# A change to a kernel

A Trainium2 kernel in raw Bass. Each change is traced through the code before it is run; then its result is given, and at the end why.

## The inputs

From the reference program:

~~~python
D_MODEL = 1024
BATCH = 1
SEQ = 256
DEPTH = 2
CHUNK = 64
PLE_DIM = 256
N_MIXERS = 2
N_LAYERS_A = (DEPTH + 1) // 2
N_LAYERS_B = DEPTH // 2
EPS = 1e-6
GMLP_BLOCK = 128
GMLP_DIM = 2 * D_MODEL
GMLP_GROUPS = 8
GMLP_GROUP_DIM = GMLP_DIM // GMLP_GROUPS
MLSTM_INNER = 2 * D_MODEL
MLSTM_HEADS = 8
MLSTM_HEAD_DIM = MLSTM_INNER // MLSTM_HEADS
MLSTM_CONV = 4
QKV_BLOCK = 4
QKV_NBLK = MLSTM_INNER // QKV_BLOCK
D_FF = 2816
N_EXPERTS = 8
TOP_K = 2
kernel_name = 'hybrid_gmlp_mlstm_moe_streaming'
~~~

The reference program's inputs, by name, type and shape:

~~~text
x: float32 [1, 256, 1024]
p: float32 [2, 1, 256, 256]
norm_mix: float32 [2, 1024]
norm_ffn: float32 [2, 1024]
norm_ple: float32 [2, 1024]
norm_final: float32 [1024]
ga_w_in: float32 [1, 1024, 4096]
ga_ln_g: float32 [1, 2048]
ga_ln_b: float32 [1, 2048]
ga_w_s: float32 [1, 8, 128, 128]
ga_b_s: float32 [1, 8, 128]
ga_w_out: float32 [1, 2048, 1024]
mb_w_in: float32 [1, 1024, 4096]
mb_conv_w: float32 [1, 4, 2048]
mb_conv_b: float32 [1, 2048]
mb_wq: float32 [1, 512, 4, 4]
mb_wk: float32 [1, 512, 4, 4]
mb_wv: float32 [1, 512, 4, 4]
mb_w_gate: float32 [1, 6144, 16]
mb_b_gate: float32 [1, 16]
mb_norm_g: float32 [1, 2048]
mb_skip: float32 [1, 2048]
mb_w_out: float32 [1, 2048, 1024]
fd_w_gate: float32 [1, 1024, 2816]
fd_w_up: float32 [1, 1024, 2816]
fd_w_down: float32 [1, 2816, 1024]
fe_router: float32 [1, 1024, 8]
fe_w_gate: float32 [1, 8, 1024, 2816]
fe_w_up: float32 [1, 8, 1024, 2816]
fe_w_down: float32 [1, 8, 2816, 1024]
ple_w_proj: float32 [2, 256, 1024]
ple_w_gate: float32 [2, 1024, 1024]
~~~

## The kernel

This version passes the check below. Parts that the changes do not touch are left out, as marked.

~~~python
from contextlib import ExitStack
import concourse.bass as bass
from concourse import mybir
F32 = mybir.dt.float32
F32R = mybir.dt.float32r
I32 = mybir.dt.int32
ALU = mybir.AluOpType
ACT = mybir.ActivationFunctionType
AX = mybir.AxisListType
P = 128
EPS = 1e-6
BIG = 3.0e38
# ... lines 13 to 23 left out
def build(nc, A, out):
    _, T, D = A["x"].shape
    NT = T // P
    KD = D // P
# ... lines 28 to 31 left out
    KG = GD // P
    H = A["mb_w_gate"].shape[-1] // 2
# ... lines 34 to 36 left out
    CONV = A["mb_conv_w"].shape[1]
    NBLK = A["mb_wq"].shape[1]
    QB = A["mb_wq"].shape[2]
    E = A["fe_router"].shape[-1]
    F = A["fd_w_gate"].shape[-1]
    FB = 256
    NB = F // FB
    CW = 512
# ... lines 45 to 47 left out
    FU = len(ffn_order)
    units = []
    in_order = [4, 5, 6, 7, 0, 1, 2, 3]
    U_GIN = len(units)
# ... lines 52 to 54 left out
    U_FFN = len(units)
# ... lines 56 to 59 left out
    U_MIN = len(units)
# ... lines 61 to 63 left out
    U_MOE = len(units)
    U_PLE1 = U_MOE + E * FU
    ple1_units = [("out", (A["ple_w_proj"][1],), 0, 0)] + [("out", (A["ple_w_gate"][1],), i, 0) for i in range(KD // 2)]
    SLOTS = 11
    LENT = 4
    EARLY = SLOTS - LENT
# ... lines 70 to 77 stand in the diff
            return u // EARLY
        return early_uses[slot_of(u)] + (u - U_MOE) // SLOTS
    with ExitStack() as ctx:
        base = (nc.sbuf_base + 31) // 32 * 32
        UNIT = 2048
        KB = 1024
        O_RING = 0
        O_HI = O_RING + SLOTS * 8 * KB
        O_X = O_HI + HIS * 8 * KB
        O_XN = O_X + 8 * KB
        O_HTH = O_XN + 8 * KB
        O_HTL = O_HTH + 8 * KB
# ... lines 90 to 92 left out
        def at(name, off, shape, dt=F32):
            return nc.alloc_sbuf_tensor_at(name, shape, dt, offset=base + off)
        def const(name, shape, dt=F32):
            n = 1
            for s in shape[1:]:
                n *= s
            t = at(name, cursor[0], shape, dt)
            cursor[0] += (4 * n + 31) // 32 * 32
            return t
        raw = at("raw_weights", O_RING, [P, SLOTS, UNIT])
        wlo = at("weights_lo", O_RING, [P, SLOTS, UNIT], F32R)
        whi = at("weights_hi", O_HI, [P, HIS, UNIT], F32R)
        x = at("x_res", O_X, [P, NT, D])
        xn = at("x_normed", O_XN, [P, NT, D])
        hTh = at("hT_hi", O_HTH, [P, KD, T], F32R)
        hTl = at("hT_lo", O_HTL, [P, KD, T], F32R)
        ident = const("ident", [P, P])
        tri_incl = const("tri_incl", [P, P])
        tri_strict = const("tri_strict", [P, P])
        ones = const("ones", [P, P])
        far = const("masked_far", [P, P])
        slot_iota = const("slot_iota", [P, P])
        earlier = const("earlier_expert", [P, E, E])
# ... lines 116 to 121 left out
        b_gate = const("b_gate", [1, 2 * H])
# ... lines 123 to 128 stand in the diff
        gates = const("gates", [P, NT, 2 * H])
# ... lines 130 to 153 left out
        O_PH = cursor[0]
        assert base + O_PH + 3 * 16 * KB + 4352 <= nc.sbuf_usable_end, (O_PH, nc.sbuf_usable_end)
        uT = at("uT", O_PH, [P, KG, T])
# ... lines 157 to 164 left out
        gtmp = at("gmlp_tmp", O_PH + 44 * KB, [P, 2, NT, P])
# ... lines 166 to 171 stand in the diff
        def sz(c, n=1):
            return lent_halves[:, c // 8, 1, c % 8:c % 8 + n, :]
# ... lines 174 to 179 left out
        xpad = at("xm_padded", O_PH + 48 * KB, [P, 4, CONV - 1 + T])
# ... lines 181 to 217 left out
        ps = [ctx.enter_context(nc.psum_tensor(f"bank{i}", [P, 512], F32)) for i in range(8)]
        def sem(name):
            return ctx.enter_context(nc.semaphore(name))
# ... lines 221 to 223 left out
        unit_used = sem("unit_used")
        x_in = sem("x_in_tile_0")
        x_in2 = sem("x_in_tile_1")
# ... lines 227 to 229 left out
        ident_ready = sem("ident_ready")
# ... lines 231 to 244 left out
        x_ready = sem("x_ready")
# ... lines 246 to 251 stand in the diff
        v_gelu = sem("v_gelu")
        v_normed = sem("v_normed")
        v_ready = sem("v_ready")
        u_gelu = sem("u_gelu")
# ... lines 256 to 267 left out
        ple_sig = sem("ple_sig")
# ... lines 269 to 275 stand in the diff
        qk_copied = sem("qk_copied")
        v_copied = sem("v_copied")
        bd_used = sem("bd_used")
# ... lines 279 to 295 left out
        z_copied = sem("z_copied")
# ... lines 297 to 301 left out
        mixed_ready = sem("mixed_ready")
# ... lines 303 to 347 left out
        block = ctx.enter_context(nc.Block())
# ... lines 349 to 356 stand in the diff
                return [(lambda r, k=k: r.rearrange("p (k n) -> p k n", k=4)[:, k:k + 2, :], src[:, k:k + 2, :])
                        for k in (0, 2)]
            if kind in ("out", "down"):
                w = tensors[-1]
                src = w[2 * i * P:(2 * i + 2) * P, :].rearrange("(k p) n -> p k n", p=P)
                return [(lambda r, k=k: r.rearrange("p (k n) -> p k n", k=2)[:, k, :], src[:, k, :]) for k in (0, 1)]
            parts = []
            for j in (0, 1):
                src = tensors[j][4 * h * P:(4 * h + 4) * P, i * FB:(i + 1) * FB].rearrange("(k p) n -> p k n", p=P)
# ... lines 366 to 368 left out
        def _(sp):
            def load(s, unit):
                for dst, src in unit_parts(*unit):
                    sp.dma_start(dst(raw[:, s, :]), src).then_inc(landed[s], 16)
            sp.dma_start(x[:, 0, :], A["x"][0, 0:P, :]).then_inc(x_in, 16)
            sp.dma_start(x[:, 1, :], A["x"][0, P:2 * P, :]).then_inc(x_in2, 16)
            for u in range(U_MOE):
                if u >= EARLY:
                    sp.wait_ge(unit_used, u - EARLY + 1)
                load(slot_of(u), units[u])
            def expert_unit(e, j):
# ... lines 380 to 397 stand in the diff
            sp.wait_ge(out_done, 16 * NT)
        @block.gpsimd
        def _(pool):
            n = [0]
            def link(ins):
                n[0] += 1
                ins.then_inc(pool_step, 1)
                pool.wait_ge(pool_step, n[0])
# ... lines 406 to 432 left out
            for t in range(NT):
                pool.wait_ge(v_normed, t + 1)
# ... lines 435 to 441 stand in the diff
                for j in range(3):
# ... lines 443 to 456 left out
        def _(act):
            a = nc.scalar
            steps = [0]
            def link(ins):
                steps[0] += 1
                ins.then_inc(act_step, 1)
                act.wait_ge(act_step, steps[0])
            hi_next = [0]
            def split_hi(end):
                while hi_next[0] < end:
                    u = hi_next[0]
                    act.wait_ge(landed[slot_of(u)], 32 * (uses_before(u) + 1))
                    if u >= HIS:
                        act.wait_ge(unit_used, u - HIS + 1)
                    for half in HALVES:
                        a.copy(whi[:, u % HIS, half], raw[:, slot_of(u), half]).then_inc(hi_ready, 1)
                    hi_next[0] += 1
# ... lines 474 to 479 left out
            def turn_hi(r, g0):
                for kp in range(KD // 2):
                    act.wait_ge(turned, (KD // 2) * r + kp + 1)
                    for k in (0, 1):
                        ins = a.activation(hTh[:, 2 * kp + k, :], ps[4 + kp][:, T * k:T * (k + 1)], ACT.Copy,
                                           scale=vec_b[:, g0 + 2 * kp + k:g0 + 2 * kp + k + 1])
                    ins.then_inc(hi_turned, 1)
# ... lines 487 to 512 left out
            act.dma_start(w_gate[:], A["mb_w_gate"][0].rearrange("(k p) n -> p k n", p=P)).then_inc(mlstm_in, 16)
# ... lines 514 to 530 stand in the diff
                    gate_hi(2 * i - 3)
# ... lines 532 to 539 left out
            def embedding_hi(l):
                act.wait_ge(p_turned, l + 1)
                a.copy(pTh[:].rearrange("p k t -> p (k t)"), ps[3][:]).then_inc(p_hi, 1)
            def ffn_hi(base_unit):
                act.dma_start(p_tok[:], A["p"][0, 0].rearrange("(t p) n -> p t n", p=P)).then_inc(p_in[0], 16)
                for b in range(NB + 2):
                    if b < NB:
                        un = base_unit + gu_pos[b] + 2
# ... lines 548 to 554 stand in the diff
                    if 1 <= b <= NB:
                        act.wait_ge(hid_turned, b)
                        a.copy(hidTh[:, (b - 1) % 2].rearrange("p j t -> p (j t)"), ps[2][:]).then_inc(hidT_hi, 1)
                    if b >= 2:
                        split_hi(base_unit + down_pos[b - 2] + 2)
                    if b == NB - 2:
# ... lines 561 to 570 stand in the diff
                            act.wait_ge(sums, 3 * (2 + 2 * l) + 2 * t + h + 1)
                        else:
                            act.wait_ge(unit_used, base_unit + 5)
                        a.activation(psig[:, t, h * CW:(h + 1) * CW], ps[4 + 2 * t + h][:], ACT.Sigmoid,
                                     scale=rstd[:, t:t + 1]).then_inc(ple_sig, 1)
# ... lines 576 to 583 stand in the diff
                            item = (2 * i + pr) * 4 + j
                            act.wait_ge(qkv_mm, item + 1)
                            c = 4 * i + 2 * pr
# ... lines 587 to 603 stand in the diff
                        ins = a.activation(xc(c)[:, 0, :], xpad[:, cc, 0:T], ACT.Identity, scale=vec_a[:, c:c + 1],
                                           bias=vec_a[:, CONV * KI + c:CONV * KI + c + 1])
# ... lines 606 to 623 stand in the diff
                def decay(h):
# ... lines 625 to 627 left out
                    a.activation(wexp[:, h % 2, :], arg[:], ACT.Exp, scale=-1.0).then_inc(decay_ready, 1)
                def take_num(h):
                    act.wait_ge(num_mm, h + 1)
                    a.copy(num[:, h].rearrange("p t d -> p (t d)"), ps[2][:]).then_inc(num_copied, 1)
                    a.copy(qn[:, :, h], ps[3][:, 0:NT]).then_inc(qn_copied, 1)
                for h in range(H):
# ... lines 634 to 641 stand in the diff
                def gate_z(g):
                    a.activation(sz(2 * g, 2), sz(2 * g, 2), ACT.Sigmoid).then_inc(z_ready, 1)
                def take_mixed(g):
                    act.wait_ge(mixed_ready, g + 1)
                    a.copy(ohi[:, 2 * g:2 * g + 2, :], otmp[:, g % 2]).then_inc(mixed_hi, 1)
                act.wait_ge(z_copied, 6)
                gate_z(0)
                gate_z(1)
# ... lines 650 to 656 stand in the diff
                for g in range(3, H):
# ... lines 658 to 663 left out
            def experts():
# ... lines 665 to 667 left out
                for kp in (0, 2):
                    act.wait_ge(turned, (KD // 2) * XR_MOE + kp + 1)
                    for k in (2 * kp, 2 * kp + 1):
                        ins = a.activation(hT32[:, k, :], ps[4 + kp][:, (k % 2) * T:(k % 2 + 1) * T], ACT.Copy,
                                           scale=vec_b[:, 3 * KD + k:3 * KD + k + 1])
# ... lines 673 to 693 left out
                def gathered_hi(e, o):
                    for b in range(2):
                        act.wait_ge(e_gathered, e * 2 + (2 * o + b + 1))
                        a.copy(xgh[:, 4 * b:4 * b + 4, :].rearrange("p k s -> p (k s)"), ps[6 + b][:]).then_inc(e_xg_hi, 1)
                def y_hi(e):
                    act.wait_ge(unit_used, e * FU + (U_MOE + FU))
                    for b in range(2):
                        a.activation(yh[:, b * CW:(b + 1) * CW], ps[4 + b][:], ACT.Copy, scale=c_slot[:, 0:1]).then_inc(e_y_hi, 1)
                def blocks(e, o, span, more):
# ... lines 703 to 709 stand in the diff
                                a.copy(whi[:, (U_MOE + j) % HIS, half], raw[:, s, half]).then_inc(hi_ready, 1)
                            hi_next[0] += 1
                    for b in span:
                        if b < NB:
                            un = gu_pos[b] + 2
                            split_e(un + 2)
                            act.wait_ge(unit_used, e * FU + (U_MOE + o * FU + un))
# ... lines 717 to 744 left out
                hi_next[0] += U_MOE + (E - 1) * FU
            experts()
            ple(1, XR_PLE1, U_PLE1, 5 * KD, U_PLE1 + 5)
# ... lines 748 to 754 stand in the diff
            d = nc.vector
            steps = [0]
            def link(ins):
                steps[0] += 1
                ins.then_inc(dve_step, 1)
                dve.wait_ge(dve_step, steps[0])
            lo_next = [0]
            def split_lo(end):
                while lo_next[0] < end:
                    u = lo_next[0]
                    for n, half in enumerate(HALVES):
                        dve.wait_ge(hi_ready, 2 * u + n + 1)
                        d.tensor_tensor(wlo[:, slot_of(u), half], raw[:, slot_of(u), half], whi[:, u % HIS, half].bitcast(F32),
                                        ALU.subtract).then_inc(lo_ready, 1)
                    lo_next[0] += 1
            def rsqrt(y, v_in, tmp, done=None):
                link(d.tensor_scalar(y.bitcast(I32), v_in.bitcast(I32), -0.5, RSQRT_SEED, ALU.mult, ALU.add))
                for step in range(3):
                    link(d.scalar_tensor_tensor(out=tmp, in0=y, scalar=-0.5, in1=y, op0=ALU.mult, op1=ALU.mult))
                    link(d.tensor_tensor(tmp, tmp, v_in, ALU.mult))
                    ins = d.scalar_tensor_tensor(out=y, in0=tmp, scalar=1.5, in1=y, op0=ALU.add, op1=ALU.mult)
                    if step == 2 and done is not None:
                        ins.then_inc(done, 1)
                    else:
                        link(ins)
            def normalise(r):
                if r:
                    dve.wait_ge(x_ready, NT * r)
                else:
                    dve.wait_ge(x_in2, 16)
                link(d.tensor_tensor_reduce(xn[:, 1, :], x[:, 1, :], x[:, 1, :], 1.0, 0.0, ALU.mult, ALU.add, ss[:, 1:2]))
                if r == XR_MOE:
# ... lines 787 to 795 stand in the diff
                            dve.wait_ge(final_in, 16)
                        d.scalar_tensor_tensor(out=xn[:, t, :], in0=x[:, t, :], scalar=rstd[:, t:t + 1], in1=g_row[:],
                                               op0=ALU.mult, op1=ALU.mult).then_inc(xn_ready, 1)
                    elif r == XR_MOE:
                        if not t:
# ... lines 801 to 808 stand in the diff
                    for k in (2 * kp, 2 * kp + 1):
                        ins = d.tensor_scalar(hT32[:, k, :], ps[4 + kp][:, (k % 2) * T:(k % 2 + 1) * T],
                                              vec_b[:, 3 * KD + k:3 * KD + k + 1], None, ALU.mult)
                    ins.then_inc(hT32_odd, 1)
            def turn_lo(r, g0, nth):
                for kp in range(KD // 2):
                    dve.wait_ge(hi_turned, (KD // 2) * nth + kp + 1)
                    for k in (0, 1):
                        kk = 2 * kp + k
                        ins = d.scalar_tensor_tensor(out=hTl[:, kk, :], in0=ps[4 + kp][:, T * k:T * (k + 1)],
                                                     scalar=vec_b[:, g0 + kk:g0 + kk + 1], in1=hTh[:, kk, :].bitcast(F32),
                                                     op0=ALU.mult, op1=ALU.subtract)
                    ins.then_inc(h_ready, 1)
# ... lines 822 to 840 left out
            for i in range(4):
                split_lo(U_GIN + 2 * i + 4)
                for t in range(NT):
                    dve.wait_ge(v_gelu, NT * i + t + 1)
                    ins = d.bn_stats(ln_stats[:, t, i, :], v[:, t, i * CW:(i + 1) * CW])
                link(ins)
                split_lo(U_GIN + 2 * i + 5)
                if i == 2:
                    dve.wait_ge(prep_turned, 4)
# ... lines 850 to 855 stand in the diff
            rsqrt(rstd[:], var[:], newton[:, 0:NT])
            for t in range(NT):
                d.tensor_scalar(v[:, t, :], v[:, t, :], ln_mv[:, t, 0:1], rstd[:, t:t + 1],
                                ALU.subtract, ALU.mult).then_inc(v_normed, 1)
            def gate(g):
# ... lines 861 to 863 left out
                dve.wait_ge(u_gelu, g + 1)
                d.tensor_tensor(gprod[:, g % 2].rearrange("p c n t -> p (c n t)"), gtmp[:].rearrange("p c n t -> p (c n t)"),
                                uT[:, 2 * g:2 * g + 2, :].rearrange("p c t -> p (c t)"), ALU.mult).then_inc(gated, 1)
                dve.wait_ge(gated_hi, g + 1)
                d.tensor_tensor(glo[:, 2 * g:2 * g + 2, :].rearrange("p c (n t) -> p c n t", n=NT).rearrange("p c n t -> p n c t"),
# ... lines 869 to 874 stand in the diff
                    gate(2 * i - 3)
# ... lines 876 to 885 left out
            for b in range(NB + 2):
                if b < NB:
                    un = U_FFN + gu_pos[b] + 2
# ... lines 889 to 898 left out
                if b >= 2:
                    split_lo(U_FFN + down_pos[b - 2] + 2)
                if b == NB - 2:
# ... lines 902 to 909 stand in the diff
                    for h in range(2):
                        dve.wait_ge(ple_sig, 4 * l + 2 * t + h + 1)
                        s = psig[:, t, h * CW:(h + 1) * CW]
# ... lines 913 to 915 left out
                    ins.then_inc(x_ready, 1)
# ... lines 917 to 926 stand in the diff
# ... lines 927 to 932 left out
                for i in range(4):
                    un = U_MIN + 2 * i + 2
# ... lines 935 to 940 stand in the diff
                        for cc in range(4):
                            c = 4 * i + cc
                            ins = d.scalar_tensor_tensor(out=xc(c)[:, 0, :], in0=xpad[:, cc, j:j + T],
                                                         scalar=vec_a[:, KI * j + c:KI * j + c + 1], in1=xc(c)[:, 0, :],
                                                         op0=ALU.mult, op1=ALU.add)
# ... lines 946 to 951 stand in the diff
                link(d.tensor_copy(gates[:].rearrange("p t g -> p (t g)"), ps[7][:, 0:NT * 2 * H]))
                link(d.tensor_scalar(gate_t[:], gates[:, :, H:], -1.0, None, ALU.mult))
# ... lines 954 to 976 left out
# ... lines 977 to 982 stand in the diff
# ... lines 983 to 1020 left out
                def mix_out(g):
                    dve.wait_ge(hn_turned, g + 1)
                    dve.wait_ge(skip_ready, 2 * g + 2)
                    for k in range(2):
                        c = 2 * g + k
                        ins = d.scalar_tensor_tensor(out=otmp[:, g % 2, k, :], in0=ps[4 + g % 4][:, k * T:(k + 1) * T],
                                                     scalar=vec_a[:, (CONV + 1) * KI + c:(CONV + 1) * KI + c + 1], in1=xc(c)[:, 0, :],
                                                     op0=ALU.mult, op1=ALU.add)
                    link(ins)
                    dve.wait_ge(z_ready, g + 1)
                    d.tensor_tensor(otmp[:, g % 2], otmp[:, g % 2], sz(2 * g, 2), ALU.mult).then_inc(mixed_ready, 1)
                    dve.wait_ge(mixed_hi, g + 1)
                    d.tensor_tensor(olo[:, 2 * g:2 * g + 2, :], otmp[:, g % 2], ohi[:, 2 * g:2 * g + 2, :].bitcast(F32),
                                    ALU.subtract).then_inc(mixed_lo, 1)
                for h in range(H):
                    decay(h)
                    if h:
# ... lines 1038 to 1050 stand in the diff
                for g in range(3, H):
                    split_lo(U_MOUT + g + 1)
                    mix_out(g)
                add_to_x(0, 3, U_MOE)
# ... lines 1055 to 1061 stand in the diff
                link(ins)
                lj = logits[:].unsqueeze(2).to_broadcast([P, NT, E, E])
# ... lines 1064 to 1138 left out
                def y_lo(e):
                    for b in range(2):
                        dve.wait_ge(e_y_hi, e * 2 + (b + 1))
                        d.scalar_tensor_tensor(out=yl[:, b * CW:(b + 1) * CW], in0=ps[4 + b][:], scalar=c_slot[:, 0:1],
                                               in1=yh[:, b * CW:(b + 1) * CW].bitcast(F32), op0=ALU.mult, op1=ALU.subtract).then_inc(e_y_lo, 1)
# ... lines 1144 to 1148 left out
                def blocks(e, o, span, more):
# ... lines 1150 to 1156 stand in the diff
                                                ALU.subtract).then_inc(lo_ready, 1)
                            lo_next[0] += 1
                    for b in span:
# ... lines 1160 to 1179 left out
                            embedding_lo(1)
# ... lines 1181 to 1186 stand in the diff
                blocks(0, 0, range(SPLIT_AT), True)
# ... lines 1188 to 1208 left out
        def _(pe):
# ... lines 1210 to 1214 left out
            def hi(u):
                return whi[:, u % HIS, :]
# ... lines 1217 to 1232 stand in the diff
                pe.wait_ge(h_ready, (KD // 2) * nth + k // 2 + 1)
            def tokens_out(u0, banks, nth, first):
# ... lines 1235 to 1246 left out
            def features_out(u0, hf, banks, nth, first, cgs=range(4)):
                for cg in cgs:
                    for kk in range(4):
# ... lines 1250 to 1255 left out
                        ins = mm3(ps[banks[cg // 2]][:, (cg % 2) * T:(cg % 2 + 1) * T], hi(u0 + hf)[:, c0:c0 + P],
                                  lo(u0 + hf)[:, c0:c0 + P], hTh[:, k, :], hTl[:, k, :],
                                  start=k == 0 and cg % 2 == 0, stop=k == 7, skip_group_check=True)
                if 3 in cgs:
                    ins.then_inc(unit_used, 1)
            def rows_out(u, sh, sl, b0, first, last):
                def one(kk, t, h):
                    w0 = kk * D + h * CW
                    return mm3(ps[b0 + 2 * t + h][:], sh(kk, t), sl(kk, t), hi(u)[:, w0:w0 + CW], lo(u)[:, w0:w0 + CW],
                               start=first and kk == 0, stop=last and kk == 1)
                if last and not first:
                    pe.wait_ge(lo_ready, 2 * u + 2)
                    for t in range(NT):
                        for h in range(2):
                            for kk in range(2):
                                ins = one(kk, t, h)
                            if 2 * t + h < 3:
                                ins.then_inc(sums, 1)
                else:
                    for kk in range(2):
                        pe.wait_ge(lo_ready, 2 * u + kk + 1)
                        for t in range(NT):
# ... lines 1278 to 1287 stand in the diff
                    pe.wait_ge(v_gelu, NT * (i - 1))
                tokens_out(U_GIN + 2 * i, (2 * (i % 2), 2 * (i % 2) + 1), 0, i == 0)
                if i == 1:
# ... lines 1291 to 1293 left out
                    m.transpose(ps[4][:, 0:na], rows_a[0:na, :], ident[0:na, 0:na]).then_inc(prep_turned, 1)
                    for b in range(2):
# ... lines 1296 to 1301 stand in the diff
                pe.wait_ge(v_ready, NT)
# ... lines 1303 to 1308 left out
            for i in range(4):
# ... lines 1310 to 1323 stand in the diff
                         0, g == 0, g == G - 1)
# ... lines 1325 to 1366 left out
            dense_ffn()
# ... lines 1368 to 1374 stand in the diff
                     0, True, True)
            ple(0, XR_PLE0, U_PLE0, 2)
            def mlstm():
                turn(XR_MLSTM)
                def project(i):
                    pe.wait_ge(bd_ready, i + 1)
                    pe.wait_ge(xc_ready, i + 1)
                    for pr in range(2):
                        n0 = (2 * i + pr) * 4
                        for j in range(4):
# ... lines 1385 to 1392 left out
                            bank = ps[4 + item % 3]
# ... lines 1394 to 1414 left out
                        if pr == 1:
                            ins.then_inc(bd_used, 1)
                for i in range(4):
                    if i >= 2:
# ... lines 1419 to 1424 stand in the diff
                    if i == 1:
                        pe.wait_ge(xm_copied, 4)
                    if i >= 2:
                        pe.wait_ge(z_copied, 2 + 4 * (i - 2))
                    features_out(U_MIN + 8 + 2 * i, hf, (Z_BANKS[i], Z_BANKS[i] + 1), 3, False, cgs)
                pe.wait_ge(xm_copied, 3)
# ... lines 1431 to 1512 left out
            def experts():
# ... lines 1514 to 1583 left out
                def back(e, t, b0=6):
# ... lines 1585 to 1589 left out
                    for h in range(2):
                        m.matmul(ps[b0 + h][:], pickT[:, t, :], yh[:, h * CW:(h + 1) * CW], start=True, stop=False)
                        m.matmul(ps[b0 + h][:], pickT[:, t, :], yl[:, h * CW:(h + 1) * CW], start=False, stop=True).then_inc(e_back, 1)
# ... lines 1593 to 1599 stand in the diff
                                for kk in range(4):
# ... lines 1601 to 1668 left out
~~~

## The check

Each version is built for the chip and then run in the instruction-level simulator with its race detector on. The run must end, and the outputs must be finite and agree with the reference within bounds. A version can fail by a data race, a semaphore race, a deadlock, NaN or inf, wrong values, a read of memory that it has not written, or a refusal by the build. The simulator fills memory that was never written with NaN and refuses most reads of bytes that still belong to an earlier tile.

## Change 1, to the kernel above

~~~diff
--- before.py
+++ after.py
@@ -70,8 +70,10 @@
     HIS = 3
     HALVES = (slice(0, 1024), slice(1024, 2048))
     assert FU % SLOTS == 0 and FU % HIS == 0
+    def moe_slot(j):
+        return (j + U_MOE % EARLY) % SLOTS
     def slot_of(u):
-        return u % EARLY if u < U_MOE else (u - U_MOE) % SLOTS
+        return u % EARLY if u < U_MOE else moe_slot(u - U_MOE)
     early_uses = [len([u for u in range(U_MOE) if u % EARLY == s]) if s < EARLY else 0 for s in range(SLOTS)]
     def uses_before(u):
         if u < U_MOE:
@@ -123,6 +125,8 @@
         ss = const("sum_squares", [P, NT])
         var = const("variance", [P, NT])
         rstd = const("rstd", [P, NT])
+        rstd_bc = const("rstd_along_tokens", [P, T])
+        table_probe = const("table_probe", [P, NT])
         newton = const("newton", [P, NT * H])
         ln_stats = const("ln_stats", [P, NT, 4, 6])
         ln_mv = const("ln_mv", [P, NT, 2])
@@ -166,6 +170,7 @@
         ln_g = at("ln_g", O_LENT, [P, GD])
         ln_b = at("ln_b", O_LENT + 8 * KB, [P, GD])
         gprod = at("gmlp_prod", O_XN, [P, 2, 2, NT, P])
+        diag = at("rstd_diagonal", O_PH + 48 * KB, [P, NT, P])
         lent_halves = at("xc_and_z", O_LENT, [P, 2, 2, KI // 2, T])
         def xc(c, n=1):
             return lent_halves[:, c // 8, 0, c % 8:c % 8 + n, :]
@@ -246,6 +251,10 @@
         squares = sem("squares")
         xn_ready = sem("xn_ready")
         rstd_ready = sem("rstd_ready")
+        diag_ready = sem("diag_ready")
+        bc_mm = sem("rstd_spread_mm")
+        bc_ready = sem("rstd_spread_ready")
+        u_scaled = sem("u_scaled")
         turned = sem("turned")
         hi_turned = sem("hi_turned")
         h_ready = sem("h_ready")
@@ -269,7 +278,6 @@
         bd_ready = sem("bd_ready")
         xm_copied = sem("xm_copied")
         conv_first = sem("conv_first")
-        pad_ready = sem("pad_ready")
         conv_done = sem("conv_done")
         xc_ready = sem("xc_ready")
         qkv_mm = sem("qkv_mm")
@@ -349,8 +357,6 @@
         SPLIT_AT, PICK_AT, GATHER_AT = 4, 6, 8
         Z_BANKS = (0, 2, 0, 0)
         XR_GMLP, XR_FFN, XR_PLE0, XR_MLSTM, XR_MOE, XR_PLE1, XR_FINAL = range(7)
-        XN_NTH = {XR_GMLP: 0, XR_MLSTM: 1, XR_FINAL: 2}
-        RSTD_NTH = {XR_FFN: 0, XR_PLE0: 1, XR_MOE: 2, XR_PLE1: 3}
         def unit_parts(kind, tensors, i, h):
             if kind == "in":
                 src = tensors[0][4 * h * P:(4 * h + 4) * P, i * CW:(i + 1) * CW].rearrange("(k p) n -> p k n", p=P)
@@ -380,18 +386,19 @@
                 kind, b, h = ffn_order[j]
                 return (kind, (A["fe_w_gate"][0, e], A["fe_w_up"][0, e], A["fe_w_down"][0, e]), b, h)
             for m in range(SLOTS):
-                if m < EARLY:
-                    sp.wait_ge(unit_used, max(u for u in range(U_MOE) if slot_of(u) == m) + 1)
+                slot_m = moe_slot(m)
+                if slot_m < EARLY:
+                    sp.wait_ge(unit_used, max(u for u in range(U_MOE) if slot_of(u) == slot_m) + 1)
                 else:
-                    sp.wait_ge(mixed_ready, H // 2 if m < EARLY + 2 else H)
-                load(m, expert_unit(0, m))
+                    sp.wait_ge(mixed_ready, H // 2 if slot_m < EARLY + 2 else H)
+                load(slot_m, expert_unit(0, m))
             with sp.Fori(0, E - 1) as e:
                 for j in range(SLOTS, SLOTS + FU):
                     sp.wait_ge(unit_used, e * FU + (U_MOE + j - SLOTS + 1))
-                    load(j % SLOTS, expert_unit(e + 1 if j >= FU else e, j % FU))
+                    load(moe_slot(j), expert_unit(e + 1 if j >= FU else e, j % FU))
             for j in range(SLOTS, FU):
                 sp.wait_ge(unit_used, (E - 1) * FU + U_MOE + j - SLOTS + 1)
-                load(j % SLOTS, expert_unit(E - 1, j))
+                load(moe_slot(j), expert_unit(E - 1, j))
             for i, unit in enumerate(ple1_units):
                 sp.wait_ge(unit_used, U_PLE1 + i - SLOTS + 1)
                 load(slot_of(U_PLE1 + i), unit)
@@ -435,7 +442,7 @@
                 link(g.tensor_tensor(v[:, t, :], v[:, t, :], ln_g[:], ALU.mult))
                 g.tensor_tensor(v[:, t, :], v[:, t, :], ln_b[:], ALU.add).then_inc(v_ready, 1)
             pool.wait_ge(mlstm_in, 16 * 5)
-            pool.wait_ge(turned, 4 * (XR_MLSTM + 1))
+            pool.wait_ge(rstd_ready, XR_MLSTM + 1)
             for i in range(KI // 4):
                 if i:
                     pool.wait_ge(bd_used, i)
@@ -514,17 +521,21 @@
             act.dma_start(b_gate[:], A["mb_b_gate"]).then_inc(mlstm_in, 16)
             act.dma_start(router[:], A["fe_router"][0].rearrange("(k p) e -> p k e", p=P)).then_inc(gain_in, 16)
             for i in range(4):
+                split_hi(U_GIN + 2 * i + 4)
                 act.wait_ge(unit_used, U_GIN + 2 * i + 2)
-                split_hi(U_GIN + 2 * i + 4)
+                if i == 0:
+                    act.wait_ge(rstd_ready, XR_GMLP + 1)
                 for t in range(NT):
-                    a.activation(v[:, t, i * CW:(i + 1) * CW], ps[2 * (i % 2) + t][:], ACT.Gelu).then_inc(v_gelu, 1)
+                    a.activation(v[:, t, i * CW:(i + 1) * CW], ps[2 * (i % 2) + t][:], ACT.Gelu,
+                                 scale=rstd[:, t:t + 1]).then_inc(v_gelu, 1)
                 split_hi(U_GIN + 2 * i + 5)
             for i in range(4):
                 un = U_GIN + 8 + 2 * i + 2
-                act.wait_ge(unit_used, un)
                 split_hi(un + 2)
                 for b in range(2):
-                    a.activation(uT[:, 4 * i + 2 * b:4 * i + 2 * b + 2, :], ps[2 * (i % 2) + b][:], ACT.Gelu).then_inc(u_gelu, 1)
+                    act.wait_ge(u_scaled, 2 * i + b + 1)
+                    uu = uT[:, 4 * i + 2 * b:4 * i + 2 * b + 2, :]
+                    a.activation(uu, uu, ACT.Gelu).then_inc(u_gelu, 1)
                 split_hi(un + 3)
                 if i >= 2:
                     gate_hi(2 * i - 4)
@@ -548,7 +559,7 @@
                         split_hi(un + 1)
                         act.wait_ge(unit_used, un)
                         if b == 0:
-                            act.wait_ge(rstd_ready, RSTD_NTH[XR_FFN] + 1)
+                            act.wait_ge(rstd_ready, XR_FFN + 1)
                         for t in range(NT):
                             a.activation(sg[:, t, :], ps[t][:, 0:FB], ACT.Silu, scale=rstd[:, t:t + 1]).then_inc(silu_done, 1)
                         split_hi(un + 2)
@@ -561,10 +572,12 @@
                         embedding_hi(0)
             ffn_hi(U_FFN)
             def ple(l, r, base_unit, g0, end):
+                split_hi(base_unit + 2)
                 normalise(r)
                 turn_hi(r, g0)
                 split_hi(end)
-                act.wait_ge(rstd_ready, RSTD_NTH[r] + 1)
+                act.wait_ge(rstd_ready, r + 1)
+                a.activation(table_probe[:], rstd[:], ACT.Sigmoid)
                 for t in range(NT):
                     for h in range(2):
                         if 2 * t + h < 3:
@@ -576,8 +589,8 @@
             ple(0, XR_PLE0, U_PLE0, 4 * KD, U_MIN + 1)
             def mlstm():
                 normalise(XR_MLSTM)
+                turn_hi(XR_MLSTM, KD)
                 split_hi(U_MIN + 3)
-                turn_hi(XR_MLSTM, KD)
                 def copy_qk(i):
                     for pr in range(2):
                         for j, dst in enumerate((qT, kT)):
@@ -587,17 +600,10 @@
                             a.copy(dst[:, c:c + 2, :].rearrange("p c t -> p (c t)"), ps[4 + item % 3][:]).then_inc(qk_copied, 1)
                 for i in range(4):
                     un = U_MIN + 2 * i + 2
-                    act.wait_ge(unit_used, un)
                     split_hi(un + 2)
                     if i:
                         copy_qk(i - 1)
-                        act.wait_ge(bd_used, i)
                     split_hi(un + 3)
-                    if not i:
-                        act.wait_ge(pad_ready, 1)
-                    for b in range(2):
-                        ins = a.copy(xpad[:, 2 * b:2 * b + 2, CONV - 1:], ps[2 * (i % 2) + b][:].rearrange("p (c t) -> p c t", c=2))
-                    ins.then_inc(xm_copied, 1)
                     act.wait_ge(xm_copied, i + 1)
                     for cc in range(4):
                         c = 4 * i + cc
@@ -606,18 +612,11 @@
                     ins.then_inc(conv_first, 1)
                     act.wait_ge(conv_done, i + 1)
                     a.activation(xc(4 * i, 4), xc(4 * i, 4), ACT.Silu).then_inc(xc_ready, 1)
-                def take_z(i):
-                    act.wait_ge(unit_used, U_MIN + 8 + 2 * i + 2)
-                    for b in range(2):
-                        a.copy(sz(4 * i + 2 * b, 2), ps[Z_BANKS[i] + b][:].rearrange("p (c t) -> p c t", c=2)).then_inc(z_copied, 1)
-                take_z(0)
                 split_hi(U_MIN + 12)
                 copy_qk(3)
                 act.wait_ge(forget_in, 1)
                 link(a.activation(gate_e[:], gate_t[:], ACT.Exp))
                 a.activation(gate_t[:], gate_e[:], ACT.Ln, bias=1.0).then_inc(forget_ln, 1)
-                split_hi(U_MIN + 13)
-                take_z(1)
                 split_hi(U_MIN + 15)
                 act.wait_ge(m_tok_ready, 1)
                 a.activation(emt[:], emt[:], ACT.Exp, scale=-1.0).then_inc(emt_ready, 1)
@@ -634,8 +633,6 @@
                     decay(h)
                     if h:
                         take_num(h - 1)
-                    if h == 3:
-                        take_z(2)
                     if h in (1, 3, 5):
                         split_hi(U_MIN + 16 + h // 2)
                 take_num(H - 1)
@@ -650,7 +647,6 @@
                 take_mixed(0)
                 gate_z(2)
                 take_mixed(1)
-                take_z(3)
                 split_hi(U_MOUT + 3)
                 take_mixed(2)
                 act.wait_ge(z_copied, 8)
@@ -703,7 +699,7 @@
                     def split_e(end):
                         while hi_next[0] < end + o * FU:
                             j = hi_next[0]
-                            s = j % SLOTS
+                            s = moe_slot(j)
                             act.wait_ge(landed[s], e * (32 * FU // SLOTS) + 32 * (early_uses[s] + j // SLOTS + 1))
                             act.wait_ge(unit_used, e * FU + (U_MOE + j - HIS + 1))
                             for half in HALVES:
@@ -748,7 +744,7 @@
             act.dma_start(g_row[:], A["norm_final"].partition_broadcast(P)).then_inc(final_in, 16)
             normalise(XR_FINAL)
             for t in range(NT):
-                act.wait_ge(xn_ready, NT * XN_NTH[XR_FINAL] + t + 1)
+                act.wait_ge(xn_ready, t + 1)
                 act.dma_start(out[0, t * P:(t + 1) * P, :], xn[:, t, :]).then_inc(out_done, 16)
         @block.vector
         def _(dve):
@@ -787,9 +783,9 @@
                     turn_router_side()
                 dve.wait_ge(squares, r + 1)
                 link(d.tensor_scalar(var[:], ss[:], 1.0 / D, EPS, ALU.mult, ALU.add))
-                rsqrt(rstd[:], var[:], newton[:, 0:NT], rstd_ready if r in RSTD_NTH else None)
-                if r in RSTD_NTH:
-                    dve.wait_ge(rstd_ready, RSTD_NTH[r] + 1)
+                rsqrt(rstd[:], var[:], newton[:, 0:NT], rstd_ready if r != XR_FINAL else None)
+                if r != XR_FINAL:
+                    dve.wait_ge(rstd_ready, r + 1)
                 for t in range(NT):
                     if r == XR_FINAL:
                         if not t:
@@ -801,8 +797,17 @@
                             dve.wait_ge(gain_in, 32)
                         d.scalar_tensor_tensor(out=xn[:, t, :], in0=x[:, t, :], scalar=rstd[:, t:t + 1], in1=g_row[:],
                                                op0=ALU.mult, op1=ALU.mult).then_inc(h_gained, 1)
-                    elif r in XN_NTH:
-                        d.tensor_scalar(xn[:, t, :], x[:, t, :], rstd[:, t:t + 1], None, ALU.mult).then_inc(xn_ready, 1)
+                    elif r in (XR_GMLP, XR_MLSTM):
+                        if r == XR_GMLP and not t:
+                            dve.wait_ge(ident_ready, 1)
+                        d.tensor_scalar(diag[:, t, :], ident[:], rstd[:, t:t + 1], None, ALU.mult).then_inc(diag_ready, 1)
+            def spread_rstd(nth):
+                dve.wait_ge(bc_mm, nth + 1)
+                d.tensor_copy(rstd_bc[:], ps[7][:, 0:T]).then_inc(bc_ready, 1)
+                dve.wait_ge(bc_ready, nth + 1)
+            def scaled(dst, bank):
+                return d.tensor_tensor(dst, ps[bank][:].rearrange("p (c t) -> p c t", c=2),
+                                       rstd_bc[:].unsqueeze(1).to_broadcast([P, 2, T]), ALU.mult)
             def turn_router_side():
                 for kp in (1, 3):
                     dve.wait_ge(turned, (KD // 2) * XR_MOE + kp + 1)
@@ -850,6 +855,7 @@
                     d.tensor_copy(vec_a[:], ps[4][:, 0:(CONV + 3) * KI]).then_inc(prep_copied, 1)
                     d.tensor_copy(w_sT[:, 0:4, :].rearrange("p g t -> p (g t)"), ps[5][:]).then_inc(prep_copied, 1)
                     d.tensor_copy(w_sT[:, 4:8, :].rearrange("p g t -> p (g t)"), ps[6][:]).then_inc(prep_copied, 1)
+                    spread_rstd(0)
             for t in range(NT):
                 link(d.bn_aggr(ln_mv[:, t, :], ln_stats[:, t].rearrange("p i s -> p (i s)")))
             link(d.tensor_scalar(var[:], ln_mv[:, :, 1], EPS, None, ALU.add))
@@ -869,6 +875,10 @@
                                 gprod[:, g % 2].rearrange("p c n t -> p n c t"),
                                 ghi[:, :, 2 * g:2 * g + 2, :].bitcast(F32), ALU.subtract).then_inc(gated_lo, 1)
             for i in range(4):
+                split_lo(U_GIN + 8 + 2 * i + 3)
+                dve.wait_ge(unit_used, U_GIN + 8 + 2 * i + 2)
+                for b in range(2):
+                    scaled(uT[:, 4 * i + 2 * b:4 * i + 2 * b + 2, :], 2 * (i % 2) + b).then_inc(u_scaled, 1)
                 split_lo(U_GIN + 8 + 2 * i + 5)
                 if i >= 2:
                     gate(2 * i - 4)
@@ -902,8 +912,8 @@
                     embedding_lo(0)
             add_to_x(4, 1, U_PLE0)
             def ple(l, r, base_unit, g0, nth, end):
+                split_lo(base_unit + 2)
                 turn_lo(r, g0, nth)
-                split_lo(base_unit + 2)
                 normalise(r)
                 split_lo(end)
                 for t in range(NT):
@@ -917,10 +927,9 @@
             ple(0, XR_PLE0, U_PLE0, 4 * KD, 2, U_MIN + 1)
             newton3 = newton[:].rearrange("p (t h) -> p t h", t=NT)
             def mlstm():
+                turn_lo(XR_MLSTM, KD, 3)
+                split_lo(U_MIN + 2)
                 normalise(XR_MLSTM)
-                split_lo(U_MIN + 2)
-                turn_lo(XR_MLSTM, KD, 3)
-                d.memset(xpad[:, :, 0:CONV - 1], 0.0).then_inc(pad_ready, 1)
                 split_lo(U_MIN + 3)
                 def copy_v(i):
                     for pr in range(2):
@@ -935,6 +944,14 @@
                     split_lo(un + 2)
                     if i:
                         copy_v(i - 1)
+                        dve.wait_ge(bd_used, i)
+                    else:
+                        spread_rstd(1)
+                        link(d.memset(xpad[:, :, 0:CONV - 1], 0.0))
+                    dve.wait_ge(unit_used, un)
+                    for b in range(2):
+                        ins = scaled(xpad[:, 2 * b:2 * b + 2, CONV - 1:], 2 * (i % 2) + b)
+                    ins.then_inc(xm_copied, 1)
                     split_lo(un + 3)
                     dve.wait_ge(conv_first, i + 1)
                     for j in range(1, CONV):
@@ -946,6 +963,11 @@
                         if j < CONV - 1:
                             link(ins)
                     ins.then_inc(conv_done, 1)
+                def take_z(i):
+                    dve.wait_ge(unit_used, U_MIN + 8 + 2 * i + 2)
+                    for b in range(2):
+                        scaled(sz(4 * i + 2 * b, 2), Z_BANKS[i] + b).then_inc(z_copied, 1)
+                take_z(0)
                 split_lo(U_MIN + 12)
                 copy_v(3)
                 dve.wait_ge(gates_mm, 1)
@@ -977,6 +999,7 @@
                 split_lo(U_MIN + 14)
                 dve.wait_ge(m_turned, 1)
                 d.tensor_tensor(emt[:], b_tok[:], ps[7][:, 96:96 + NT * H].rearrange("p (t h) -> p t h", t=NT), ALU.add).then_inc(m_tok_ready, 1)
+                take_z(1)
                 def decay(h):
                     dve.wait_ge(scores_mm, h + 1)
                     if h:
@@ -1038,13 +1061,17 @@
                         stats(h - 1)
                     if h == 1:
                         split_lo(U_MIN + 15)
+                    if h == 3:
+                        take_z(2)
                     if h in (2, 4):
                         split_lo(U_MIN + 15 + h // 2)
                     if h == 5:
                         norm_heads(0)
                 split_lo(U_MOUT + 2)
-                for g in range(3):
-                    mix_out(g)
+                mix_out(0)
+                mix_out(1)
+                take_z(3)
+                mix_out(2)
                 split_lo(U_MOUT + 3)
                 stats(H - 1)
                 norm_heads(1)
@@ -1055,7 +1082,6 @@
             mlstm()
             def experts():
                 normalise(XR_MOE)
-                split_lo(U_MOE + 2)
                 dve.wait_ge(logits_mm, 1)
                 for t in range(NT):
                     ins = d.tensor_scalar(logits[:, t, :], ps[0][:, t * E:(t + 1) * E], rstd[:, t:t + 1], None, ALU.mult)
@@ -1150,7 +1176,7 @@
                     def split_e(end):
                         while lo_next[0] < end + o * FU:
                             j = lo_next[0]
-                            s = j % SLOTS
+                            s = moe_slot(j)
                             for n, half in enumerate(HALVES):
                                 dve.wait_ge(hi_ready, e * (2 * FU) + (2 * (U_MOE + j) + n + 1))
                                 d.tensor_tensor(wlo[:, s, half], raw[:, s, half], whi[:, (U_MOE + j) % HIS, half].bitcast(F32),
@@ -1181,6 +1207,7 @@
                         if b >= NB:
                             split_e(down_pos[b - 2] + 3)
                 pick_tokens(0, 0)
+                split_lo(U_MOE + 2)
                 gathered_lo(0, 0)
                 split_lo(U_MOE + HIS)
                 lo_next[0] = HIS
@@ -1217,16 +1244,15 @@
             def lo(u):
                 return wlo[:, slot_of(u), :]
             def turn(r):
-                src = xn if r in XN_NTH else x
                 for t in range(NT):
-                    if r in XN_NTH:
-                        pe.wait_ge(xn_ready, NT * XN_NTH[r] + t + 1)
+                    if r == XR_GMLP:
+                        pe.wait_ge((x_in, x_in2)[t], 16)
                     elif r in (XR_FFN, XR_MOE):
                         pe.wait_ge(x_ready, NT * r - 1 + t)
                     else:
                         pe.wait_ge(x_ready, NT * r)
                     for k in range(KD):
-                        ins = m.transpose(ps[4 + k // 2][:, (k % 2) * T + t * P:(k % 2) * T + (t + 1) * P], src[:, t, k * P:(k + 1) * P], ident[:])
+                        ins = m.transpose(ps[4 + k // 2][:, (k % 2) * T + t * P:(k % 2) * T + (t + 1) * P], x[:, t, k * P:(k + 1) * P], ident[:])
                         if t == NT - 1 and k % 2 == 1:
                             ins.then_inc(turned, 1)
             def h_is(nth, k):
@@ -1278,10 +1304,15 @@
                             for h in range(2):
                                 ins = one(kk, t, h)
                 ins.then_inc(unit_used, 1)
+            def spread(nth):
+                pe.wait_ge(diag_ready, NT * nth + NT)
+                for t in range(NT):
+                    ins = m.matmul(ps[7][:, t * P:(t + 1) * P], ones[:], diag[:, t, :], start=True, stop=True)
+                ins.then_inc(bc_mm, 1)
             pe.wait_ge(ident_ready, 1)
+            turn(XR_GMLP)
             pe.wait_ge(gain_rows_in, 16 * 3)
             m.transpose(ps[1][:, 0:6 * KD], rows_b[0:6 * KD, :], ident[0:6 * KD, 0:6 * KD]).then_inc(prep_turned, 1)
-            turn(XR_GMLP)
             pe.wait_ge(gains_copied, 1)
             for i in range(4):
                 if i >= 2:
@@ -1296,6 +1327,7 @@
                         for g in range(4):
                             ins = m.transpose(ps[5 + b][:, g * P:(g + 1) * P], w_s[:, 4 * b + g, :], ident[:])
                         ins.then_inc(prep_turned, 1)
+                    spread(0)
             def mix(g):
                 if g >= 4:
                     pe.wait_ge(gated_lo, g - 3)
@@ -1310,14 +1342,14 @@
                 if i < 2:
                     pe.wait_ge(v_gelu, NT * (i + 3))
                 else:
-                    pe.wait_ge(u_gelu, 2 * (i - 1))
+                    pe.wait_ge(u_scaled, 2 * (i - 1))
                 if i == 3:
                     pe.wait_ge(prep_copied, 3)
                     for g in range(4):
                         mix(g)
                 for hf in range(2):
                     features_out(U_GIN + 8 + 2 * i, hf, (2 * (i % 2), 2 * (i % 2) + 1), 0, False)
-            pe.wait_ge(u_gelu, 8)
+            pe.wait_ge(u_scaled, 8)
             for g in range(G):
                 pe.wait_ge(gated_lo, g + 1)
                 rows_out(U_GOUT + g, lambda kk, t: ghi[:, t, 2 * g + kk, :], lambda kk, t: glo[:, 2 * g + kk, t * P:(t + 1) * P],
@@ -1368,7 +1400,7 @@
             def ple(l, r, base_unit, nth):
                 turn(r)
                 for i in range(KD // 2):
-                    pe.wait_ge(h_ready, (KD // 2) * (nth + 1))
+                    pe.wait_ge(h_ready, (KD // 2) * nth + i + 1)
                     rows_out(base_unit + 1 + i, lambda kk, t: hTh[:, 2 * i + kk, t * P:(t + 1) * P],
                              lambda kk, t: hTl[:, 2 * i + kk, t * P:(t + 1) * P], 4, i == 0, i == KD // 2 - 1)
             rows_out(U_PLE0, lambda kk, t: pTh[:, kk, t * P:(t + 1) * P], lambda kk, t: pTl[:, kk, t * P:(t + 1) * P],
@@ -1419,6 +1451,8 @@
                         pe.wait_ge(xm_copied, i - 1)
                     for hf in range(2):
                         features_out(U_MIN + 2 * i, hf, (2 * (i % 2), 2 * (i % 2) + 1), 3, i == 0)
+                    if i == 0:
+                        spread(1)
                     if i:
                         project(i - 1)
                 def z_block(i, hf, cgs=range(4)):
@@ -1593,7 +1627,7 @@
                 def blocks(e, o, span, more):
                     def unit(j, half):
                         pe.wait_ge(lo_ready, e * (2 * FU) + (2 * (o * FU + U_MOE + j) + half + 1))
-                        return whi[:, (U_MOE + j) % HIS, :], wlo[:, j % SLOTS, :]
+                        return whi[:, (U_MOE + j) % HIS, :], wlo[:, moe_slot(j), :]
                     for b in span:
                         if b < NB:
                             for hf in range(2):
~~~

### Trace

1. The hunks, in order.
   - `moe_slot`: rotates the expert ring slots. The SP loads, both `split_e` functions and PE `unit` follow it.
   - New consts `rstd_bc`, `table_probe`; new overlay `diag` at O_PH+48 KB; new semaphores `diag_ready`, `bc_mm`, `bc_ready`, `u_scaled`; `pad_ready` and the NTH maps are gone.
   - Pool waits `rstd_ready` 4 instead of `turned` 16.
   - ACT: scaled v Gelu, in-place Gelu on `uT`, earlier `split_hi` in `ple`, a Sigmoid probe; the `xpad` and z copies leave.
   - DVE: `diag`, `spread_rstd`, `scaled`, `take_z`; `split_lo` moves ahead of `turn_lo` in `ple` and behind `pick_tokens`.
   - PE: `turn` always reads `x`; `spread` writes bank 7; `ple` waits `h_ready` per i.

2. Ring rotation. Units: 24 for GMLP, 33 for the FFN (U_PLE0=57), 5 for PLE (U_MIN=62), 16+8 after that, so U_MOE=86 and 86%7=2. m=0..4 go to slots 2..6, whose last users are units 79..83, with waits 80..84. m=5,6 take slots 7,8 (`mixed_ready` 4), m=7,8 take 9,10 (`mixed_ready` 8), and m=9,10 take 0,1 with waits 85,86. Slots 7 and 8 hold chunks 0..7, finished by groups 0..3. Each slot gets one load per 11 logical units, so `early_uses[s] + j // SLOTS` still counts correctly. FU=33 is divisible by 11, so the loop body repeats. This is consistent.

3. Is `rstd` overwritten while ACT reads it? The LayerNorm `rsqrt(rstd...)` comes after DVE waits `v_gelu` 8, the last scaled Gelu. `rstd_ready` now rises once for each r from 0 to 5 (LayerNorm passes no `done`), so `r + 1` matches.

4. Spread 0. PE writes `ps[7][:, 0:T]` at i=1, after `tokens_out` has needed the full first turn. ones.T @ diag gives `rstd[n]` in every row, with one closed group per t. DVE copies it at i=2, after the `prep_copied` increments, so could `mix(3)` overwrite bank 7 on `prep_copied` 3 alone? PE also waits `u_scaled` 4 at i=3, and those instructions follow the wait on `bc_ready`. Ordered.

5. `uT`. `scaled` reads banks 0,1 for i=0 and 2,3 for i=1. PE at i=2 waits `u_scaled` 2 and at i=3 waits 4, then 8 before `rows_out` on banks 0..3. ACT waits `u_scaled` 2i+b+1 before the in-place Gelu, and DVE waits `u_gelu` before `gate`. For a cycle at i=2: DVE needs `unit_used` 14 and lo up to unit 14; ACT has done `split_hi(16)`, whose unit 15 needs `unit_used` 13. No cycle.

6. MLSTM spread and `xpad`. `diag` takes 1 KB at `xpad`'s start. DVE waits `bc_mm` 2 before the memset and the writes, so PE has read it. `spread(1)` follows the i=0 matmuls, which waited all of `h_ready` for nth 3, so bank 7 is drained. `project(0)` waits `xc_ready` 1, behind the copy from bank 7. `dve.wait_ge(bd_used, i)` moved along with the `xpad` write. The operands are one PSUM input and one SBUF input on VectorE, writing fp32, which is legal.

7. z. `take_z(i)` raises `z_copied` to 2i+2. `z_block(2)` waits 2 and `z_block(3)` waits 6. `gate_z(2)` runs after `z_copied` 6, and the later groups after 8. `take_z(3)` sits after `mix_out(1)`, while ACT reaches `take_mixed(1)` without needing z_copied 8. The PE waits that guard banks 2 and 3 before the first head are in lines left out.

8. `ple`. The turn puts chunks k in `ps[4 + k // 2]`, so pairs kp=0,1,2,3 fill banks 4,5,6,7. ACT `turn_hi` reads `ps[4 + kp]`, then DVE `turn_lo` reads the same bank and ends with `ins.then_inc(h_ready, 1)`. For PLE0, nth is 2, so `h_ready` goes 9,10,11,12 as banks 4,5,6,7 are drained in turn.

9. What does PE write there? `rows_out(base_unit + 1 + i, ..., 4, i == 0, ...)` has b0=4 and its output is `ps[b0 + 2 * t + h]`: banks 4,5,6,7 for every kk, starting with i=0. The old wait was `(KD // 2) * (nth + 1)` = 12, i.e. all four banks drained. The new one is `(KD // 2) * nth + i + 1` = 9 at i=0: only bank 4 drained.

10. Does another wait close it? At i=0, `first and last` is not the case, so `rows_out` takes the else branch: `pe.wait_ge(lo_ready, 2 * u + kk + 1)` with u=58, i.e. 117 and 118. DVE now runs `split_lo(base_unit + 2)` = up to unit 58 inclusive before `turn_lo`, so 118 is reached before any bank is read. ACT likewise does `split_hi(base_unit + 2)` first. The old order put this split after `turn_lo`, but that protection has moved away too. `unit_used` and `turned` say nothing about DVE's reads. `hi_turned` for kp=1 is not implied by `h_ready` 9 either.

11. The trip in numbers. After `h_ready` 9, PE issues the matmuls for t=0,h=0 into bank 4, then t=0,h=1 into bank 5 with start=True. DVE is about to read, or is reading, `ps[5]` for k=2,3, and ACT may be on banks 5 to 7. Nothing orders those reads against the PE writes. By i=1 the wait is 10, but banks 6 and 7 were already written at i=0. The Trainium skill's PSUM page says a TensorE write and a VectorE or ScalarE read in one bank and quadrant at once is a collision. Overwritten banks would also put wrong values into `hTh` and `hTl`, but the unordered access comes before those.

12. Does the same per-chunk wait harm other phases? `features_out` and `tokens_out` under `h_is` write banks 0 to 3, apart from the turned banks 4 to 7, so they are safe. The second `ple` repeats the fault.

13. Weighing. Space growth is about 1 KB, against a total that cannot be formed. The ring, spread and z changes close on printed lines. The PLE wait is missing its edge on every schedule, since no semaphore lies between `turn_lo`'s reads of banks 5 to 7 and `rows_out` at i=0. The forecast is that the race detector reports a PSUM data race in the first `ple`, ahead of any comparison of values.

Verdict before the run: it fails with a data race (chance of passing: 4 in 100).

### Result

The version failed with a data race.

~~~text
PsumBankConflict: PSUM bank conflict (core 0): PE WRITE(bank5) and the earlier Activation READ(bank5) both use PSUM bank 5, partitions 0-31, and nothing orders them: the earlier instruction is Activation instruction #218 and engine PE is only synchronized with Activation instructions through #216.
Prior Instruction I-1392 : ACT Activation out=[dt.float32r@hT_hi_54_set+768:[[2048, 128], [1, 256]]] in=[dt.float32@bank5_set+256:[[512, 128], [1, 256]], 0, dt.float32@vec_b_65_set+35:[[48, 128], [1, 1]], 0] func=ActivationFunctionType.Copy  update:S[hi_turned]++1
Current Instruction I-6280 :  PE Matmult out=[dt.float32@bank5_set:[[512, 128], [1, 512]]] in=[dt.float32r@weights_hi_51_set+2560:[[6144, 128], [1, 512]], dt.float32r@hT_hi_54_set:[[2048, 128], [1, 128]]] start_tensor_calc=True stop_tensor_calc=False tile_size=(128, 128) tile_position=(0, 0) 
~~~

## Trying a fix

Steps 9 to 11 found this: `rows_out` in `ple` writes all four turned banks at i=0 behind `h_ready` 9. The message's PE WRITE(bank5) with `start_tensor_calc=True` is that matmul. Its Activation READ(bank5), #218, is `turn_hi` for kp=1, k=1, one past the #216 that PE knows.

~~~diff
--- before.py
+++ after.py
@@ -1401,5 +1401,5 @@
                 turn(r)
                 for i in range(KD // 2):
-                    pe.wait_ge(h_ready, (KD // 2) * nth + i + 1)
+                    pe.wait_ge(h_ready, (KD // 2) * (nth + 1))
                     rows_out(base_unit + 1 + i, lambda kk, t: hTh[:, 2 * i + kk, t * P:(t + 1) * P],
                              lambda kk, t: hTl[:, 2 * i + kk, t * P:(t + 1) * P], 4, i == 0, i == KD // 2 - 1)
~~~

The full count comes after DVE's last bank read, and each DVE read waited on `hi_turned`, so both readers of banks 4 to 7 precede the first matmul, in both `ple` calls. No cycle appears: neither `turn_hi` nor `turn_lo` needs a unit of this phase consumed, and the splits now before them need only earlier ones. No space is added. The remaining risk is a later fault that the first one hid, in the z order, the rotated ring or left-out lines. Chance of passing: 80 in 100.

The patched version passed the check.

The run confirms that waiting for `h_ready` 12 closes the fault in the simulator's check; the patched version was not run on a chip. It cures the fault by putting back the old wait, and gives up the intended overlap: bank 4's first matmuls could start at 9. The cause's "one past the #216" is false: #218 is two past it. "in both `ple` calls" guesses at the second PE call, which is left out.

## Why change 1 failed

The deciding rule, in the message and on the Trainium skill's PSUM page, is that different engines need ordering on one bank and quadrant. Before the change the wait for 12 protected all four banks. That page has a TensorE write against a ScalarE read raising an error with wrong data, so on a chip the same could follow wherever the two accesses overlap in time (not run).

The trace in hindsight. The forecast was right. Steps 9 and 10 decided it, and step 11 named both readers; the message names ACT.

Step 10 names the wrong test in "`first and last` is not the case": the phrase holds at i=0, but the printed test is `if last and not first:`. At i=0 `last` is False, so the else branch it reached is right. Its "118 is reached before any bank is read" holds only for DVE's reads: ACT starts `turn_hi` after its own `split_hi` and does not wait for `lo_ready` 118.

The bank 2 and 3 guards in step 7 rested on left-out lines, so step 13's claim that the z changes "close on printed lines" is false. Step 12's "The second `ple` repeats the fault" rests on a PE call not printed; if that call uses the same function, the patched line mends it too. The patched version's passing run settles step 7's doubt for the simulator's check.

To carry over. When a single wait for all drained PSUM banks is split into one wait per loop trip, check which banks each trip writes, not only which input chunk it reads. Check also whether splits moved ahead of the drain have removed another edge.
